# A change to a kernel

A Trainium2 kernel in raw Bass. Each change is traced through the code before it is run; then its result is given, and at the end why.

## The inputs

From the reference program:

~~~python
D_MODEL = 1024
BATCH = 1
SEQ = 2048
DEPTH = 1
N_MIXERS = 3
LN_EPS = 1e-5
NORM_EPS = 1e-6
CONV_K = 4
GDN_HEADS = 8
GDN_DK = 128
GDN_DV = 128
GDN_QK = GDN_HEADS * GDN_DK
GDN_V = GDN_HEADS * GDN_DV
GDN_CHUNK = 64
LRU_WIDTH = D_MODEL
LRU_BLOCKS = 16
LRU_BW = LRU_WIDTH // LRU_BLOCKS
RG_C = 8.0
NSA_HEADS = 16
NSA_GROUPS = 4
NSA_HPG = NSA_HEADS // NSA_GROUPS
NSA_DK = 64
NSA_Q = NSA_HEADS * NSA_DK
NSA_KV = NSA_GROUPS * NSA_DK
CMP_LEN = 32
CMP_STRIDE = 16
CMP_HID = 256
SLC_LEN = 64
N_SEL = 16
WINDOW = 512
Q_BLOCK = 128
N_GROUPS = 4
EXP_PER_GROUP = 8
N_EXPERTS = N_GROUPS * EXP_PER_GROUP
TOP_K = 2
D_EXPERT = 512
EXPERT_BLOCK = 256
NEG = -1e30
BIG = 1e30
kernel_name = 'hybrid_gdn_rglru_nsa_hmoe_trunk'
~~~

The reference program's inputs, by name, type and shape:

~~~text
x: float32 [1, 2048, 1024]
c: float32 [1, 1024]
ada_w: float32 [1, 1024, 6144]
ada_b: float32 [1, 6144]
ln1_g: float32 [1, 1024]
ln1_b: float32 [1, 1024]
ln2_g: float32 [1, 1024]
ln2_b: float32 [1, 1024]
gdn_w_in: float32 [1, 1024, 4112]
gdn_conv_w: float32 [1, 4, 3072]
gdn_a_log: float32 [1, 8]
gdn_dt_bias: float32 [1, 8]
gdn_norm_g: float32 [1, 128]
gdn_w_out: float32 [1, 1024, 1024]
lru_w_in: float32 [0, 1024, 2048]
lru_conv_w: float32 [0, 4, 1024]
lru_conv_b: float32 [0, 1024]
lru_w_a: float32 [0, 16, 64, 64]
lru_b_a: float32 [0, 1024]
lru_w_x: float32 [0, 16, 64, 64]
lru_b_x: float32 [0, 1024]
lru_lambda: float32 [0, 1024]
lru_w_out: float32 [0, 1024, 1024]
nsa_w_in: float32 [0, 1024, 2608]
nsa_pe_k: float32 [0, 32, 64]
nsa_pe_v: float32 [0, 32, 64]
nsa_ck_w1: float32 [0, 2048, 256]
nsa_ck_w2: float32 [0, 256, 64]
nsa_cv_w1: float32 [0, 2048, 256]
nsa_cv_w2: float32 [0, 256, 64]
nsa_w_out: float32 [0, 1024, 1024]
moe_w_grp: float32 [1, 1024, 4]
moe_b_grp: float32 [1, 4]
moe_w_exp: float32 [1, 1024, 32]
moe_b_exp: float32 [1, 32]
moe_w_gate: float32 [1, 32, 1024, 512]
moe_w_up: float32 [1, 32, 1024, 512]
moe_w_down: float32 [1, 32, 512, 1024]
~~~

## The kernel

This version passes the check below. Parts that the changes do not touch are left out, as marked.

~~~python
import concourse.bass as bass
from concourse import mybir
from contextlib import ExitStack
F32 = mybir.dt.float32
F32R = mybir.dt.float32r
I32 = mybir.dt.int32
U32 = mybir.dt.uint32
ALU = mybir.AluOpType
ACT = mybir.ActivationFunctionType
AX = mybir.AxisListType
P = 128
D = 1024
SEQ = 2048
KT = D // P
H = 8
NT = SEQ // P
QT = 4
# ... lines 18 to 20 left out
G, EPG = 4, 8
E = G * EPG
DE = 512
FT = DE // P
TAPS = 4
NSC = 7
def allocators(nc, ctx, phase):
# ... lines 28 to 30 left out
    def sb(name, shape, dtype=F32):
        return ctx.enter_context(nc.sbuf_tensor(f"{phase}_{name}", shape, dtype))
    def ps(name, shape, dtype=F32):
        return ctx.enter_context(nc.psum_tensor(f"{phase}_{name}", shape, dtype))
    def sem(name):
# ... lines 36 to 43 stand in the diff
        cond = sb("cond", [P, KT])
        cond_tanh = sb("cond_tanh", [P, KT])
        ada = [sb(f"ada{i}", [P, KT, D]) for i in range(2)]
        bias_row = sb("bias_row", [1, 6 * D])
# ... lines 48 to 69 left out
        c_loaded, small_loaded, wab_loaded, x_loaded, mod_stored, cols_loaded, hm_stored, sc_stored = (
            sem(n) for n in "c_loaded small_loaded wab_loaded x_loaded mod_stored cols_loaded hm_stored sc_stored".split())
        ada_loaded = [sem("ada_loaded0"), sem("ada_loaded1")]
        (cond_ready, cond_tanh_ready, ident_ready, part_done, part_added, part_fixed, x_transposed, x_mod, hm_hi, hm_lo,
         wab_hi_ready, wab_lo_ready, ab_done, ab_saved, chain, chain_act, cum_done, const_ready) = (
            sem(n) for n in ("cond_ready cond_tanh_ready ident_ready part_done part_added part_fixed x_transposed x_mod "
                             "hm_hi hm_lo wab_hi_ready wab_lo_ready ab_done ab_saved chain chain_act cum_done "
                             "const_ready").split())
# ... lines 78 to 82 left out
        def _(sp):
            with nc.allow_non_contiguous_dma(reason="one value on each partition"):
                sp.dma_start(cond[:], c.rearrange("b (k p) -> p (b k)", p=P)).then_inc(c_loaded, 16)
            for j in range(2):
                sp.dma_start(ada[j][:], ada_v[:, :, j * D:(j + 1) * D]).then_inc(ada_loaded[j], 16)
                if j == 0:
                    sp.dma_start(bias_row[:], ada_b).then_inc(small_loaded, 16)
                    sp.dma_start(dt_row[:], dt_bias.to_broadcast([P, H])).then_inc(small_loaded, 16)
                    sp.dma_start(al_row[:], a_log.to_broadcast([P, H])).then_inc(small_loaded, 16)
# ... lines 92 to 100 left out
            with nc.allow_non_contiguous_dma(reason="one value on each partition"):
# ... lines 102 to 203 left out
        def _(dve):
# ... lines 205 to 243 left out
            nc.vector.tensor_tensor(W(0), a_part, dt_row[:].unsqueeze(1).to_broadcast([P, NT, H]), ALU.add).then_inc(chain, 1)
# ... lines 245 to 271 left out
            nc.vector.tensor_tensor(W(0), W(7), al_row[:].unsqueeze(1).to_broadcast([P, NT, H]), ALU.mult).then_inc(chain, 1)
# ... lines 273 to 290 left out
PRIME = 2
# ... lines 292 to 294 left out
def deltanet_phase(nc, hm_split, gate_scalars, w_in, conv_w, norm_g, mixed):
    with ExitStack() as ctx:
        sb, ps, sem = allocators(nc, ctx, "delta")
# ... lines 298 to 329 left out
        v_beta = sb("v_beta", [P, QW])
        w_neg, v_new, o_norm = expo, sq_k, grow
        o_out = sb("o_out", [P, QW])
# ... lines 333 to 338 stand in the diff
        o_sum = sb("o_sum", [P, QT])
        rq = sb("rq", [P, QT])
        o_s = sb("o_s", [P, 3, QT])
        pa = [ps(f"pa{i}", [P, QW]) for i in range(2)]
        b0, b1, b2, b3, b4, b5 = (ps(f"b{i}", [P, QW]) for i in range(6))
        tiles = lambda t: t[:].rearrange("p (t n) -> p t n", t=QT)
# ... lines 345 to 352 stand in the diff
            primed.append(sem(name))
            return primed[-1]
        def stages(names):
            return [stage(n) for n in names.split()]
        hi_split = stages("hi_split0 hi_split1")
        lo_split = stages("lo_split0 lo_split1")
        projected = stages("projected_q projected_k projected_v projected_z")
# ... lines 360 to 365 left out
        (scal_copied, conv_copied, k_tr, q_tr, v_tr, kk_gram, cum_rows, kq_gram, sq_k_done, sq_q_done, sums_done, eps_done,
         r_done, br_done, brg_done, kend_done, expo_done, decay_exp, decay_masked, grow_done, q_grown_done, br_rows,
         k_beta_done, k_end_done, v_beta_done, attn_done, lower_raw, lower_done) = stages(
            "scal_copied conv_copied k_tr q_tr v_tr kk_gram cum_rows kq_gram sq_k_done sq_q_done sums_done eps_done "
# ... lines 370 to 377 left out
        w_mm, w_done, o_ready, o_sq, o_sum_done, o_c1, o_c2, o_c3, o_c4, o_c5, o_s_done, o_scaled, o_tr, o_done, out_stored = stages(
            "w_mm w_done o_ready o_sq o_sum_done o_c1 o_c2 o_c3 o_c4 o_c5 o_s_done o_scaled o_tr o_done out_stored")
# ... lines 380 to 385 left out
        def through(i):
            return i + 1 + PRIME
        def all_items(eng, item):
            with eng.Fori(0, ITEMS // 2 - 1) as pair:
# ... lines 390 to 394 left out
        def _(sp):
            for s in primed:
                sp.sem_inc(s, PRIME)
            sp.dma_start(scal_all[:].rearrange("p i s t -> p (i s t)"), gate_scalars).then_inc(setup_loaded, 16)
            with nc.allow_non_contiguous_dma(reason="one value on each partition"):
                for c in range(3):
                    for j in range(TAPS):
                        sp.dma_start(conv_all[:, :, c, j],
                                     conv_w[j, c * D:(c + 1) * D].rearrange("(h p) -> p h", p=P)).then_inc(setup_loaded, 16)
# ... lines 404 to 430 stand in the diff
                    load_weights(q * H + h + 2, (h + 2) & (H - 1))
                    store(q * H + h)
            for h in range(H):
# ... lines 434 to 436 left out
            sp.wait_ge(out_stored, 16 * ITEMS + PRIME)
        @block.gpsimd
        def _(pool):
# ... lines 440 to 445 stand in the diff
            pool.wait_ge(consts, 6)
            nc.gpsimd.affine_select(out=ident[:], in_=ident[:], compare_op=ALU.not_equal, fill=1.0, base=0,
                                    pattern=[[-1, P]], channel_multiplier=1).then_inc(consts, 1)
# ... lines 449 to 462 left out
            pool.wait_ge(setup_loaded, 16 * 14)
            nc.gpsimd.tensor_scalar(half_norm_g[:], half_norm_g[:], 0.5, 1.0, ALU.mult, ALU.mult).then_inc(consts, 1)
            def copy_taps(i, par):
                pool.wait_ge(setup_loaded, 16 * 14)
                pool.wait_ge(tap[3][2], through(i - 2))
                nc.gpsimd.tensor_copy(conv_w_item[par][:].rearrange("p c t -> p (c t)"),
                                      conv_all[:, bass.ds(i & (H - 1), 1)].rearrange("p a c t -> p (a c t)")).then_inc(conv_copied, 1)
            def copy_scalars(i, par):
                pool.wait_ge(setup_loaded, 16 * 14)
                pool.wait_ge(o_done, through(i - 2))
                nc.gpsimd.tensor_copy(scal[par][:].rearrange("p s t -> p (s t)"),
                                      scal_all[:, bass.ds(i, 1)].rearrange("p a s t -> p (a s t)")).then_inc(scal_copied, 1)
            def split_low(i, par, j):
                if j == 0:
                    pool.wait_ge(projected[3], through(i - 2))
                pool.wait_ge(w_loaded[j % 2], 64 * (2 * i + j // 2 + 1))
                pool.wait_ge(hi_split[j % 2], 2 * i + j // 2 + 1 + PRIME)
                part = slice(j * PK, (j + 1) * PK)
                nc.gpsimd.tensor_tensor(w_lo[par][:, part].rearrange("p k c n -> p (k c n)"),
                                        w_raw[j % 2][:].rearrange("p k c n -> p (k c n)"),
# ... lines 483 to 492 stand in the diff
                nc.gpsimd.tensor_tensor(r_qk[:], sums[:], half_neg[:], ALU.pow).then_inc(r_done, 1)
                pool.wait_ge(r_done, V)
                pool.wait_ge(scal_copied, V)
# ... lines 496 to 538 left out
        def _(act):
            def split_high(i, par, j):
                act.wait_ge(projected[3], through(i - 2))
                act.wait_ge(lo_split[j % 2], 2 * i + j // 2 + PRIME)
                act.wait_ge(w_loaded[j % 2], 64 * (2 * i + j // 2 + 1))
                nc.scalar.activation(w_hi[par][:, j * PK:(j + 1) * PK].rearrange("p k c n -> p (k c n)"),
                                     w_raw[j % 2][:].rearrange("p k c n -> p (k c n)"), ACT.Copy).then_inc(hi_split[j % 2], 1)
            def evacuate(i, c):
                V = through(i)
                head = bass.ds(i & (H - 1), 1)
# ... lines 549 to 553 left out
                act.wait_ge(projected[c], V)
# ... lines 555 to 560 left out
            def tanh_half(i, c):
# ... lines 562 to 566 left out
                else:
                    act.wait_ge(projected[3], V)
# ... lines 569 to 638 left out
        def _(dve):
# ... lines 640 to 652 left out
            def silu(i, par, c):
# ... lines 654 to 663 left out
                else:
                    dve.wait_ge(o_done, V - 2)
# ... lines 666 to 668 left out
            def merge(i, s):
# ... lines 670 to 675 left out
                nc.vector.tensor_tensor(tiles(prod), tiles(b0), level_mask[:, s, :].unsqueeze(1).to_broadcast([P, QT, P]),
                                        ALU.mult).then_inc(level_pm[s], 1)
            def update(i, s):
                V = through(i)
                if s == 0:
                    dve.wait_ge(level_pm[0], V)
                    dve.wait_ge(level_tr[LEVELS - 1], V - 1)
                    nc.vector.tensor_tensor(tiles(inv), tiles(prod), ident[:].unsqueeze(1).to_broadcast([P, QT, P]),
# ... lines 684 to 696 left out
            def new_state(i, par, t):
                V = through(i)
                S = state[:, bass.ds(i & (H - 1), 1), :].rearrange("p a n -> p (a n)")
# ... lines 700 to 705 left out
            def item(i, par, more, ahead):
# ... lines 707 to 717 left out
                nc.vector.tensor_reduce(sums[:, 1], tiles(sq_k), AX.X, ALU.add)
                dve.wait_ge(sq_q_done, V)
                nc.vector.tensor_reduce(sums[:, 0], tiles(sq_q), AX.X, ALU.add).then_inc(sums_done, 1)
# ... lines 721 to 785 left out
                dve.wait_ge(out_stored, 16 * i + PRIME)
                nc.vector.scalar_tensor_tensor(o_out[:], b2[:], half_norm_g[:], act_z[par][:], ALU.mult, ALU.mult).then_inc(o_done, 1)
# ... lines 788 to 798 left out
        def _(pe):
            def project(i, par, first, end):
                V = through(i)
                half = bass.ds((i >> 3) & 1, 1)
                for step in range(first, end):
                    c, k = divmod(step, KT)
                    if step == 0:
                        for b in range(2):
                            pe.wait_ge(hi_split[b], 2 * i + 2 + PRIME)
                            pe.wait_ge(lo_split[b], 2 * i + 2 + PRIME)
                        pe.wait_ge(hm_loaded, 16 * ((i >> 3) + 1))
# ... lines 810 to 821 left out
                    if k == KT - 1:
                        last.then_inc(projected[c], 1)
            def item(i, par, more, ahead):
# ... lines 825 to 841 left out
                for t in range(QT):
                    last = nc.tensor.matmul(one(b4, t), scal[par][:, LG, t:t + 1].to_broadcast([P, P]), upper[:],
# ... lines 844 to 848 left out
                pe.wait_ge(o_done, V - 1)
# ... lines 850 to 859 left out
                for t in range(QT):
                    last = nc.tensor.matmul(one(b5, t), br[:, t:t + 1].to_broadcast([P, P]), ident[:], start=True, stop=True)
# ... lines 862 to 895 left out
                S = state[:, bass.ds(i & (H - 1), 1), :].rearrange("p a n -> p (a n)")
# ... lines 897 to 917 left out
def mixer_output_phase(nc, mixed, w_out, x, mod_rows, ln1_g, ln1_b, w_grp, w_exp, x_scaled, hf, logits):
    with ExitStack() as ctx:
        sb, ps, sem = allocators(nc, ctx, "mixout")
# ... lines 921 to 923 left out
        gate1, g_row, b_row, scale2, shift2 = (sb(n, [P, D]) for n in "gate1 g_row b_row scale2 shift2".split())
        router_w = sb("router_w", [P, KT, G + E])
# ... lines 926 to 938 left out
        mean_var = [sb(f"mean_var{i}", [P, 2]) for i in range(2)]
        rstd = [sb(f"rstd{i}", [P, 1]) for i in range(2)]
        lg = sb("lg", [P, NT, G + E])
# ... lines 942 to 949 stand in the diff
            "mx_loaded", "x_loaded3_", "x1_stored", "hf_stored"))
        names = ("mx_hi_done mx_lo_done y_done gated summed stat_done aggr_done "
                 "var_eps rstd_done normed x1_g x1_done hf_s hf_done tr_done tr_taken logit_done logit_saved")
        primed = [sem(n) for n in names.split()]
        (mx_hi_done, mx_lo_done, y_done, gated, summed, stat_done, aggr_done,
         var_eps, rstd_done, normed, x1_g, x1_done, hf_s, hf_done, tr_done, tr_taken, logit_done, logit_saved) = primed
# ... lines 956 to 958 left out
        def through(t):
            return t + 1 + PRIME
# ... lines 961 to 964 left out
        def all_tiles(eng, tile):
            with eng.Fori(0, NT // 2 - 2) as pair:
# ... lines 967 to 971 left out
        def _(sp):
            for s in primed:
                sp.sem_inc(s, PRIME)
            for s in (*x1_stored, *hf_stored):
                sp.sem_inc(s, 16)
            def load(q, j):
                t, par = q * QT + j, j % 2
                sp.wait_ge(mx_lo_done, through(t - 2))
                sp.dma_start(mx[par][:].rearrange("p h (a n) -> p a h n", a=1),
                             mixed_v[bass.ds(q, 1), :, :, j * P:(j + 1) * P].rearrange("a p h n -> p a h n")).then_inc(mx_loaded[par], 16)
                sp.wait_ge(summed, through(t - 2))
                sp.dma_start(xt[par][:].rearrange("p (a n) -> p a n", a=1), x_v[bass.ds(q, 1), j].rearrange("a p n -> p a n")).then_inc(x_loaded[par], 16)
            def store(q, j):
                t, par = q * QT + j, j % 2
                sp.wait_ge(x1_done, through(t))
                sp.dma_start(xs_v[bass.ds(q, 1), j].rearrange("a p n -> p a n"), x1[par][:].rearrange("p (a n) -> p a n", a=1)).then_inc(x1_stored[par], 16)
                sp.wait_ge(hf_done, through(t))
                sp.dma_start(hf_v[bass.ds(q, 1), j].rearrange("a p n -> p a n"), hft[par][:].rearrange("p (a n) -> p a n", a=1)).then_inc(hf_stored[par], 16)
# ... lines 990 to 992 left out
            for h in range(2, H):
                sp.wait_ge(wo_lo_done, h - 1)
                sp.dma_start(wo_raw[h % 2][:], w_out[h * P:(h + 1) * P, :]).then_inc(wo_loaded[h % 2], 16)
                if h == 3:
                    for row, src in ((gate1, mod_rows[0:1, 2 * D:3 * D]), (g_row, ln1_g), (b_row, ln1_b),
                                     (scale2, mod_rows[0:1, 4 * D:5 * D]), (shift2, mod_rows[0:1, 3 * D:4 * D])):
                        sp.dma_start(row[:], src.to_broadcast([P, D])).then_inc(rows_loaded, 16)
            sp.dma_start(router_w[:, :, 0:G], w_grp.rearrange("(k p) n -> p k n", p=P)).then_inc(router_loaded, 16)
            sp.dma_start(router_w[:, :, G:], w_exp.rearrange("(k p) n -> p k n", p=P)).then_inc(router_loaded, 16)
# ... lines 1002 to 1005 left out
            with sp.Fori(1, NQ) as q:
# ... lines 1007 to 1013 left out
            sp.dma_start(logits, lg[:].rearrange("p t n -> p (t n)")).then_inc(logits_stored, 16)
            sp.wait_ge(logits_stored, 16)
# ... lines 1016 to 1019 left out
        def _(pool):
# ... lines 1021 to 1030 left out
            pool.wait_ge(rows_loaded, 16 * 5)
            nc.gpsimd.tensor_tensor(nrm[1][:], b_row[:], scale2[:], ALU.mult).then_inc(rows_fixed, 1)
            pool.wait_ge(rows_fixed, 1)
            nc.gpsimd.tensor_tensor(shift2[:], shift2[:], nrm[1][:], ALU.add).then_inc(rows_fixed, 1)
            nc.gpsimd.tensor_tensor(scale2[:], scale2[:], g_row[:], ALU.mult).then_inc(rows_fixed, 1)
            pool.wait_ge(rows_fixed, 3)
            nc.gpsimd.tensor_scalar(g_row[:], g_row[:], ALPHA, 1.0, ALU.mult, ALU.mult).then_inc(rows_fixed, 1)
            nc.gpsimd.tensor_scalar(b_row[:], b_row[:], ALPHA, 1.0, ALU.mult, ALU.mult).then_inc(rows_fixed, 1)
            def tile(t, par, left):
                V = through(t)
                pool.wait_ge(aggr_done, V)
                pool.wait_ge(normed, V - 2)
# ... lines 1043 to 1045 left out
                pool.wait_ge(normed, V)
# ... lines 1047 to 1053 left out
        def _(act):
# ... lines 1055 to 1064 left out
            def tile(t, par, left):
# ... lines 1066 to 1072 left out
                nc.scalar.copy(lg[:, bass.ds(t, 1), :].rearrange("p a n -> p (a n)"), pl[:, 0:G + E]).then_inc(logit_saved, 1)
            all_tiles(act, tile)
        @block.vector
        def _(dve):
# ... lines 1077 to 1083 left out
            dve.wait_ge(rows_loaded, 16 * 5)
            dve.wait_ge(rows_fixed, 5)
            def tile(t, par, left):
# ... lines 1087 to 1091 left out
                dve.wait_ge(normed, V - 2)
                nc.vector.tensor_tensor(halves(res[par]), py[par][:], halves(gate1), ALU.mult).then_inc(gated, 1)
                dve.wait_ge(gated, V)
                dve.wait_ge(x_loaded[par], loaded(t, par))
                nc.vector.scalar_tensor_tensor(res[par][:], xt[par][:], ALPHA, res[par][:], ALU.mult, ALU.add).then_inc(summed, 1)
                dve.wait_ge(summed, V)
# ... lines 1098 to 1107 stand in the diff
                dve.wait_ge(x1_g, V - 2)
                nc.vector.tensor_scalar(nrm[par][:], res[par][:], mean_var[par][:, 0:1], rstd[par][:], ALU.subtract, ALU.mult).then_inc(normed, 1)
                dve.wait_ge(normed, V)
                dve.wait_ge(x1_stored[par], stored(t - 2, par))
# ... lines 1112 to 1116 left out
        def _(pe):
# ... lines 1118 to 1132 left out
            pe.wait_ge(router_loaded, 32)
            def tile(t, par, left):
# ... lines 1135 to 1144 left out
                for k in range(KT):
                    last = nc.tensor.matmul(pl[:, 0:G + E], hf_t[:, k * P:(k + 1) * P], router_w[:, k, :], start=(k == 0), stop=(k == KT - 1))
                last.then_inc(logit_done, 1)
            all_tiles(pe, tile)
NBLK = 64
NA = 2 * NT
def routing_phase(nc, logits, b_grp, b_exp, slot_token, choice_row, choice_gate, block_ends):
    with ExitStack() as ctx:
        sb, ps, sem = allocators(nc, ctx, "route")
        lg = sb("lg4", [P, NT, G + E])
        bias = sb("bias4", [P, G + E])
# ... lines 1156 to 1160 left out
        steps128 = sb("steps128", [P, NBLK])
        strict = sb("strict", [P, P])
        ones = sb("ones4", [P, P])
        g_top, g_sum, g_prob, v_top, m1, m2, ed, den = (
            sb(n, [P, NT]) for n in "g_top g_sum g_prob v_top m1 m2 ed den".split())
# ... lines 1166 to 1174 left out
        hot_sum = sb("hot_sum", [P, NT, E])
        totals = sb("totals", [P, NT, E])
        carry = sb("carry", [P, NT, E])
        rank = sb("rank", [P, NT, E])
        count = sb("count", [P, E])
        over = sb("over", [P, E, NT])
        ends = [sb(f"ends{i}", [P, E]) for i in range(2)]
        blocks = sb("blocks", [P, E])
        base = sb("base", [P, E])
        weighted = sb("weighted", [P, 2, NT, E])
        slot = sb("slot", [P, NA])
        past = sb("past", [P, NA, NBLK])
# ... lines 1187 to 1189 left out
        blk_tok = sb("blk_tok", [P, NA, NBLK])
        gates = sb("gates", [P, 2, NT])
        rows_i = sb("rows_i", [P, NA], I32)
        slots_i = sb("slots_i", [P, NBLK], I32)
        ends_i = sb("ends_i", [1, E + 2], I32)
# ... lines 1195 to 1197 left out
        loaded, consts, const_f, group_ready, group_exp, gap_ready, gap_exp, hot_ready, counted, slots_ready, placed, step, stored = (
            sem(n) for n in "loaded4 consts4 const_f group_ready group_exp gap_ready gap_exp hot_ready counted slots_ready placed step4 stored4".split())
        block = ctx.enter_context(nc.Block())
        @block.sync
        def _(sp):
            sp.dma_start(lg[:].rearrange("p t n -> p (t n)"), logits).then_inc(loaded, 16)
            sp.dma_start(bias[:, 0:G], b_grp.to_broadcast([P, G])).then_inc(loaded, 16)
            sp.dma_start(bias[:, G:], b_exp.to_broadcast([P, E])).then_inc(loaded, 16)
# ... lines 1206 to 1221 left out
        def _(pe):
# ... lines 1223 to 1228 left out
            for a in range(NA):
                last = nc.tensor.matmul(p_slot[:, 0:NBLK], off_hot[:, a, :], blk_tok[:, a, :], start=(a == 0), stop=(a == NA - 1))
# ... lines 1231 to 1238 left out
        def _(dve):
# ... lines 1240 to 1243 left out
            nc.vector.tensor_scalar(steps128[:], lane[:, 0:NBLK], float(P), float(P), ALU.mult, ALU.add).then_inc(const_f, 1)
# ... lines 1245 to 1247 left out
            nc.vector.tensor_tensor(lg[:], lg[:], bias[:].unsqueeze(1).to_broadcast([P, NT, G + E]), ALU.add).then_inc(step, 1)
# ... lines 1249 to 1253 left out
            nc.vector.tensor_tensor(g_val[:], lg[:, :, 0:G], g_top[:].unsqueeze(2).to_broadcast([P, NT, G]), ALU.subtract).then_inc(group_ready, 1)
# ... lines 1255 to 1263 left out
            def first_hot(out, eq, top, width, n):
                dve.wait_ge(step, n)
                nc.vector.tensor_tensor(eq[:], eq[:], prefer[:, EPG - width:].unsqueeze(1).to_broadcast([P, NT, width]), ALU.mult).then_inc(step, 1)
# ... lines 1267 to 1269 left out
                nc.vector.tensor_tensor(out[:], eq[:], top[:].unsqueeze(2).to_broadcast([P, NT, width]), ALU.is_equal).then_inc(step, 1)
# ... lines 1271 to 1273 left out
            nc.vector.tensor_tensor(picked[:], lg[:, :, G:].rearrange("p t (g e) -> p t g e", g=G),
                                    g_hot[:].unsqueeze(3).to_broadcast([P, NT, G, EPG]), ALU.mult).then_inc(step, 1)
# ... lines 1276 to 1279 left out
            for c, (src, m) in enumerate(((el, m1), (el2, m2))):
# ... lines 1281 to 1284 left out
                nc.vector.tensor_tensor(e_val[:], src[:], m[:].unsqueeze(2).to_broadcast([P, NT, EPG]), ALU.is_equal).then_inc(step, 1)
# ... lines 1286 to 1293 left out
            for c in range(2):
                nc.vector.tensor_tensor(hot[:, c], g_hot[:].unsqueeze(3).to_broadcast([P, NT, G, EPG]),
                                        e_hot[c][:].unsqueeze(2).to_broadcast([P, NT, G, EPG]), ALU.mult).then_inc(step, 1)
# ... lines 1297 to 1325 left out
            nc.vector.tensor_tensor(over[:], count[:].unsqueeze(2).to_broadcast([P, E, NT]),
                                    steps128[:, 0:NT].unsqueeze(1).to_broadcast([P, E, NT]), ALU.is_gt).then_inc(step, 1)
# ... lines 1328 to 1332 left out
            nc.vector.tensor_scalar(ends[0][:], blocks[:], 1.0, None, ALU.add).then_inc(step, 1)
            n += 1
            dve.wait_ge(step, n)
            nc.vector.tensor_copy(blocks[:], ends[0][:]).then_inc(step, 1)
            n += 1
            for r in range(5):
                s, a, b = 1 << r, ends[r % 2], ends[1 - r % 2]
                dve.wait_ge(step, n)
                nc.vector.tensor_copy(b[:, 0:s], a[:, 0:s]).then_inc(step, 1)
                nc.vector.tensor_tensor(b[:, s:], a[:, s:], a[:, 0:E - s], ALU.add).then_inc(step, 1)
                n += 2
            end = ends[1]
# ... lines 1345 to 1353 left out
            nc.vector.tensor_tensor(rank[:], rank[:], base[:].unsqueeze(1).to_broadcast([P, NT, E]), ALU.add).then_inc(step, 1)
            n += 1
            dve.wait_ge(step, n)
            nc.vector.tensor_tensor(weighted[:], hots, rank[:].unsqueeze(1).to_broadcast([P, 2, NT, E]), ALU.mult).then_inc(step, 1)
# ... lines 1358 to 1363 left out
            nc.vector.tensor_tensor(past[:], slot[:].unsqueeze(2).to_broadcast([P, NA, NBLK]),
                                    steps128[:].unsqueeze(1).to_broadcast([P, NA, NBLK]), ALU.is_ge).then_inc(step, 1)
# ... lines 1366 to 1371 left out
            nc.vector.tensor_tensor(blk_tok[:], blk[:].unsqueeze(2).to_broadcast([P, NA, NBLK]),
                                    lane[:, 0:NBLK].unsqueeze(1).to_broadcast([P, NA, NBLK]), ALU.is_equal).then_inc(step, 1)
            n += 2
            dve.wait_ge(step, n)
            nc.vector.tensor_tensor(off_hot[:], off[:].unsqueeze(2).to_broadcast([P, NA, P]),
                                    lane[:].unsqueeze(1).to_broadcast([P, NA, P]), ALU.is_equal).then_inc(slots_ready, 1)
            b4 = blk_tok[:].rearrange("p (c t) b -> p c t b", c=2)
            nc.vector.tensor_tensor(b4, b4, token[:].unsqueeze(1).unsqueeze(3).to_broadcast([P, 2, NT, NBLK]), ALU.mult).then_inc(slots_ready, 1)
            dve.wait_ge(placed, 1)
            nc.vector.tensor_copy(slots_i[:], p_slot[:, 0:NBLK]).then_inc(step, 1)
# ... lines 1382 to 1391 left out
QUARTER = DE // 2
YROWS = (NBLK + 1) * P
def expert_phase(nc, hf, slot_token, block_ends, mod_rows, w_gate, w_up, w_down, y_rows):
    with ExitStack() as ctx:
        sb, ps, sem = allocators(nc, ctx, "expert")
# ... lines 1397 to 1403 left out
        hid = sb("hid", [P, DE])
        hid_hi = sb("hid_hi", [P, FT, P], F32R)
        hid_lo = sb("hid_lo", [P, FT, P], F32R)
        y_out = sb("y_out", [P, D])
        gate2 = sb("gate2", [P, D])
# ... lines 1409 to 1422 stand in the diff
        two = lambda name: [sem(f"{name}{i}") for i in range(2)]
        x_tr, x_hi_done, x_lo_done = two("x_tr"), two("x_hi_done"), two("x_lo_done")
        silu_done, hid_done, hid_tr, hid_hi_done, hid_lo_done = (
            two("silu_done"), two("hid_done"), two("hid_tr"), two("hid_hi_done"), two("hid_lo_done"))
        index_copied, gathered, up_done, down_done, y_scaled, y_stored = (
            sem(n) for n in "index_copied gathered up_done down_done y_scaled y_stored".split())
        primed = [*hi_made, *lo_made, *x_tr, *x_hi_done, *x_lo_done, *silu_done, *hid_done, *hid_tr, *hid_hi_done,
                  *hid_lo_done, index_copied, up_done, down_done, y_scaled]
# ... lines 1431 to 1433 left out
        def through(b):
            return b + 1 + PRIME
        def scaled(b):
            return b + 2 + PRIME
        def made(e):
            return 2 * e + 2 + PRIME
        def slot(u, k):
            return (SLABS * u + k) % RING
        def bounds(eng, e):
            first = eng.value_load(ends[0:1, bass.ds(e + 1, 1)], min_val=0, max_val=NBLK - 1)
            end = eng.value_load(ends[0:1, bass.ds(e + 2, 1)], min_val=1, max_val=NBLK - 1)
            return first, end
        def all_experts(eng, expert):
            with eng.Fori(0, E // UNROLL - 1) as a:
                for u in range(UNROLL):
                    expert(a * UNROLL + u, u, True)
            for u in range(UNROLL):
                expert(E - UNROLL + u, u, u < UNROLL - 1)
        def splits(eng, pairs, split):
            def ahead(e, u, first):
                eng.wait_ge(down_done, first + PRIME)
                for i in pairs:
                    if 2 * i < AHEAD:
                        split(e, u, i)
            def behind(e, u, end):
                eng.wait_ge(up_done, end + PRIME)
                for i in pairs:
                    if 2 * i >= AHEAD:
                        split(e, u, i)
# ... lines 1463 to 1466 left out
        def _(sp):
            for s in primed:
                sp.sem_inc(s, PRIME)
            sp.sem_inc(y_stored, 16)
            sp.dma_start(ends[:], block_ends).then_inc(ends_loaded, 16)
            sp.dma_start(table[:, 0:NBLK], slot_token).then_inc(table_loaded, 16)
            sp.dma_start(gate2[:], mod_rows[0:1, 5 * D:].to_broadcast([P, D])).then_inc(gate2_loaded, 16)
            with sp.Fori(0, E // UNROLL) as a:
                for u in range(UNROLL):
                    for i in range(PAIRS):
                        sp.wait_ge(hi_made[i], 2 * (a * UNROLL + u) + PRIME)
                        sp.wait_ge(lo_made[i], 2 * (a * UNROLL + u) + PRIME)
                        if i < UP_KT:
                            for s in range(2):
                                sp.dma_start(raw[i][:, :, s * DE:(s + 1) * DE].rearrange("p (a k) n -> p a k n", a=1),
                                             up_v[s][bass.ds(a, 1), u, :, 2 * i:2 * i + 2, :].rearrange("a p k n -> p a k n")
                                             ).then_inc(w_loaded[i], 16)
                        else:
                            k = 2 * (i - UP_KT)
# ... lines 1486 to 1502 stand in the diff
                pool.wait_ge(hi_made[i], made(e))
                for j in range(2):
                    k = slot(u, 2 * i + j)
# ... lines 1506 to 1512 stand in the diff
            pool.wait_ge(x_tr[1], through(0))
            gather(1)
            pool.wait_ge(ends_loaded, 16)
            for i in POOL_PAIRS:
                split(0, 0, i)
            def expert(e, u, more):
# ... lines 1519 to 1521 left out
                with pool.Fori(first, end) as b:
# ... lines 1523 to 1525 left out
                if more:
                    behind(e + 1, (u + 1) % UNROLL, end)
            all_experts(pool, expert)
            last = pool.value_load(ends[0:1, E + 1:E + 2], min_val=1, max_val=NBLK - 1)
            pool.wait_ge(gathered, 16 * (last + 2))
            pool.wait_ge(y_stored, 16 * last + 32)
        @block.scalar
        def _(act):
            def split(e, u, i):
                act.wait_ge(w_loaded[i], loaded(e, i))
                for j in range(2):
                    nc.scalar.copy(w_hi[:, slot(u, 2 * i + j), :], raw[i][:, j, :]).then_inc(hi_made[i], 1)
            ahead, behind = splits(act, range(PAIRS), split)
# ... lines 1539 to 1542 left out
            def store(b):
                act.wait_ge(y_scaled, scaled(b - 1))
                act.dma_start(y_rows[bass.ds(b * P, P), :], y_out[:]).then_inc(y_stored, 16)
            for i in range(PAIRS):
                split(0, 0, i)
                if i == 0:
                    round_x(0)
            act.wait_ge(ends_loaded, 16)
            def expert(e, u, more):
# ... lines 1552 to 1554 left out
                with act.Fori(first, end) as b:
# ... lines 1556 to 1568 left out
            last = act.value_load(ends[0:1, E + 1:E + 2], min_val=1, max_val=NBLK - 1)
            store(last)
        @block.vector
        def _(dve):
            def split(e, u, i):
                dve.wait_ge(w_loaded[i], loaded(e, i))
                for j in range(2):
                    dve.wait_ge(hi_made[i], made(e) - 1 + j)
                    k = slot(u, 2 * i + j)
                    nc.vector.tensor_tensor(w_lo[:, k, :], raw[i][:, j, :], w_hi[:, k, :].bitcast(F32), ALU.subtract).then_inc(lo_made[i], 1)
            pairs = [i for i in range(PAIRS) if i not in POOL_PAIRS]
            ahead, behind = splits(dve, pairs, split)
# ... lines 1581 to 1590 left out
            nc.vector.memset(p_y[:, 0:QW], 0.0).then_inc(y_cleared, 1)
            nc.vector.memset(p_y[:, QW:], 0.0).then_inc(y_cleared, 1)
            for i in pairs:
                split(0, 0, i)
                if i == 0:
                    low_x(0)
            dve.wait_ge(y_cleared, 2)
            dve.wait_ge(gate2_loaded, 16)
            dve.wait_ge(ends_loaded, 16)
            def expert(e, u, more):
# ... lines 1601 to 1603 left out
                with dve.Fori(first, end) as b:
# ... lines 1605 to 1618 left out
            last = dve.value_load(ends[0:1, E + 1:E + 2], min_val=1, max_val=NBLK - 1)
            scale_y(last - 1)
        @block.tensor
        def _(pe):
            def transpose_x(n):
                for k in range(QT):
                    last = nc.tensor.transpose(p_x[n][:, k * P:(k + 1) * P], x_tok[:, (n * QT + k) * P:(n * QT + k + 1) * P], ident[:])
                last.then_inc(x_tr[n], 1)
            def transpose_hid(n):
# ... lines 1628 to 1634 stand in the diff
            pe.wait_ge(ends_loaded, 16)
            def expert(e, u, more):
                first, end = bounds(pe, e)
                with pe.Fori(first, end) as b:
# ... lines 1639 to 1641 left out
                    for k in range(KT):
# ... lines 1643 to 1645 left out
                        for s, (a, w) in enumerate(((x_hi, w_hi), (x_hi, w_lo), (x_lo, w_hi))):
                            for n, out in enumerate((p_gate, p_up)):
                                last = nc.tensor.matmul(out[:], a[:, k, :], w[:, slot(u, k), n * DE:(n + 1) * DE],
# ... lines 1649 to 1668 left out
def combine_phase(nc, y_rows, choice_row, choice_gate, x_scaled, ln2_g, ln2_b, out):
    with ExitStack() as ctx:
        sb, ps, sem = allocators(nc, ctx, "combine")
# ... lines 1672 to 1683 left out
        stats = sb("stats6", [P, 2, 6])
        mean_var = pairs("mean_var6", [P, 2])
        rstd = pairs("rstd6", [P, 1])
# ... lines 1687 to 1692 stand in the diff
        names = ("idx_copied gate_copied first_scaled second_added x_added stat_done6 aggr_done6 var_eps6 "
                 "rstd_done6 mean_scaled shift_done normed6 g_done b_done")
        primed = [sem(n) for n in names.split()]
        (idx_copied, gate_copied, first_scaled, second_added, x_added, stat_done, aggr_done, var_eps, rstd_done,
         mean_scaled, shift_done, normed, g_done, b_done) = primed
        x_v, out_v = (a.rearrange("(q t p) d -> q t p d", p=P, t=2) for a in (x_scaled, out))
        block = ctx.enter_context(nc.Block())
        def through(t):
            return t + 1 + PRIME
        def arrived(t, par):
            return 8 * (t - par) + 16
        def all_tiles(eng, tile):
            with eng.Fori(0, NT // 2) as pair:
# ... lines 1706 to 1708 left out
        def _(sp):
            for s in primed:
                sp.sem_inc(s, PRIME)
            for s in out_stored:
                sp.sem_inc(s, 16)
            sp.dma_start(rows[:], choice_row).then_inc(rows_loaded, 16)
            sp.dma_start(gates[:], choice_gate).then_inc(rows_loaded, 16)
            sp.dma_start(g_row[:], ln2_g.to_broadcast([P, D])).then_inc(vec_loaded, 16)
            sp.dma_start(b_row[:], ln2_b.to_broadcast([P, D])).then_inc(vec_loaded, 16)
            def tile(t, par, pair):
                sp.wait_ge(x_added, through(t - 2))
                sp.dma_start(xt[par][:].rearrange("p (a n) -> p a n", a=1), x_v[bass.ds(pair, 1), par].rearrange("a p n -> p a n")).then_inc(x_loaded[par], 16)
            all_tiles(sp, tile)
        @block.gpsimd
        def _(pool):
# ... lines 1724 to 1726 left out
            pool.wait_ge(rows_loaded, 32)
            pool.wait_ge(vec_loaded, 32)
            def gather(t, par):
                pool.wait_ge(second_added, through(t - 2))
                for c in range(2):
# ... lines 1732 to 1740 stand in the diff
            gather(0, 0)
            gather(1, 1)
            def inverse_std(t, par):
                V = through(t)
                pool.wait_ge(aggr_done, V)
                pool.wait_ge(normed, V - 2)
# ... lines 1747 to 1753 left out
            with pool.Fori(0, NT // 2 - 1) as pair:
# ... lines 1755 to 1763 left out
        def _(act):
            act.wait_ge(rows_loaded, 32)
# ... lines 1766 to 1769 left out
            def store(t, par, pair):
                act.wait_ge(b_done, through(t))
                act.dma_start(out_v[bass.ds(pair, 1), par].rearrange("a p n -> p a n"), o[par][:].rearrange("p (a n) -> p a n", a=1)).then_inc(out_stored[par], 16)
            def normalise(t, par):
                V = through(t)
                act.wait_ge(shift_done, V)
                act.wait_ge(out_stored[par], arrived(t, par))
                nc.scalar.activation(o[par][:], res[par][:], ACT.Identity, bias=shift[par][:], scale=rstd[par][:]).then_inc(normed, 1)
# ... lines 1778 to 1780 left out
            with act.Fori(0, NT // 2 - 1) as pair:
# ... lines 1782 to 1790 left out
            act.wait_ge(out_stored[0], 8 * NT + 16)
            act.wait_ge(out_stored[1], 8 * NT + 16)
        @block.vector
        def _(dve):
            dve.wait_ge(vec_loaded, 32)
            def scale_rows(t, par):
                V = through(t)
                dve.wait_ge(normed, V)
                nc.vector.tensor_tensor(o[par][:], o[par][:], g_row[:], ALU.mult).then_inc(g_done, 1)
            def tile(t, par, pair):
# ... lines 1801 to 1804 left out
                dve.wait_ge(normed, V - 2)
                nc.vector.scalar_tensor_tensor(res[par][:], y[1][par][:], gate[par][:, 1:2], y[0][par][:], ALU.mult, ALU.add).then_inc(second_added, 1)
                dve.wait_ge(x_loaded[par], arrived(t, par))
                dve.wait_ge(second_added, V)
                nc.vector.tensor_tensor(res[par][:], res[par][:], xt[par][:], ALU.add).then_inc(x_added, 1)
                dve.wait_ge(x_added, V)
# ... lines 1811 to 1820 stand in the diff
                dve.wait_ge(shift_done, V - 1)
                nc.vector.tensor_scalar(shift_m[:], mean_var[par][:, 0:1], rstd[par][:], None, ALU.mult).then_inc(mean_scaled, 1)
                dve.wait_ge(mean_scaled, V)
                nc.vector.tensor_scalar(shift[par][:], shift_m[:], -1.0, None, ALU.mult).then_inc(shift_done, 1)
            tile(0, 0, 0)
            with dve.Fori(0, NT // 2 - 1) as pair:
# ... lines 1827 to 1833 left out
def layer(nc, x, c, ada_w, ada_b, ln1_g, ln1_b, ln2_g, ln2_b, w_in, conv_w, a_log, dt_bias, norm_g, w_out,
# ... lines 1835 to 1843 left out
    logits = scratch("logits", (P, NT * (G + E)))
    slot_token = scratch("slot_token", (P, NBLK), I32)
    choice_row = scratch("choice_row", (P, NA), I32)
    choice_gate = scratch("choice_gate", (P, NA))
    block_ends = scratch("block_ends", (1, E + 2), I32)
    y_rows = scratch("y_rows", (YROWS, D))
# ... lines 1850 to 1853 left out
    expert_phase(nc, hf, slot_token, block_ends, mod_rows, w_gate, w_up, w_down, y_rows)
    combine_phase(nc, y_rows, choice_row, choice_gate, x_scaled, ln2_g, ln2_b, out)
def kernel(**inputs):
# ... lines 1857 to 1870 left out
    for name, a in named.items():
# ... lines 1872 to 1877 left out
~~~

## The check

Each version is built for the chip and then run in the instruction-level simulator with its race detector on. The run must end, and the outputs must be finite and agree with the reference within bounds. A version can fail by a data race, a semaphore race, a deadlock, NaN or inf, wrong values, a read of memory that it has not written, or a refusal by the build. The simulator fills memory that was never written with NaN and refuses most reads of bytes that still belong to an earlier tile. The race detector takes semaphore waits and drains, with what follows from them, as order. Queue order serves between TensorE's matmuls and transposes, except in the row-tile case below; on another engine it does not order a compute instruction's write after an earlier compute instruction's read, whatever the distance. It also counts as data races, when nothing orders them, two engines on one PSUM bank and 32-partition quadrant, reads included; two matmuls from different row tiles of one tiling mode into one bank and quadrant; and two Pool instructions in which different Q7 cores both read or both write the same 16 partitions, the cores being counted from each operand's start partition. A wait on an engine's compute instruction covers its earlier compute instructions. Most reads of SBUF or PSUM bytes last written under another tensor's name are refused, padding included.

## Change 1, to the kernel above

~~~diff
--- before.py
+++ after.py
@@ -36,8 +36,6 @@
         sems.append(nc.alloc_semaphore(f"{phase}_{name}"))
         return sems[-1]
     return sb, ps, sem
-def in_register(eng, value):
-    return value if isinstance(value, int) else eng.snap(value)
 def conditioning_phase(nc, c, x, ada_w, ada_b, w_in, a_log, dt_bias, mod_rows, hm_split, gate_scalars):
     with ExitStack() as ctx:
         sb, ps, sem = allocators(nc, ctx, "cond")
@@ -333,6 +331,7 @@
         sums = sb("sums", [P, 2, QT])
         r_qk = sb("r_qk", [P, 2, QT])
         half_neg = sb("half_neg", [P, 2, QT])
+        four_eps = sb("four_eps", [P, 2, QT])
         br = sb("br", [P, QT])
         brg = sb("brg", [P, QT])
         kend_s = sb("kend_s", [P, QT])
@@ -345,8 +344,8 @@
         one = lambda t, i: t[:, i * P:(i + 1) * P]
         per_tile = lambda s: s.unsqueeze(2).to_broadcast([P, QT, P])
         LG, BETA, EG, EKD, ETOT, CUM, HBETA = range(NSC)
-        plain = "hm_loaded w_loaded0 w_loaded1 setup_loaded consts".split()
-        hm_loaded, w_loaded0, w_loaded1, setup_loaded, consts = (sem(n) for n in plain)
+        plain = "hm_loaded w_loaded0 w_loaded1 setup_loaded consts passed".split()
+        hm_loaded, w_loaded0, w_loaded1, setup_loaded, consts, passed = (sem(n) for n in plain)
         w_loaded = (w_loaded0, w_loaded1)
         primed = []
         def stage(name):
@@ -404,27 +403,24 @@
                 sp.dma_start(half_norm_g[:], norm_g.rearrange("a p -> p a")).then_inc(setup_loaded, 16)
             def load_weights(i, head):
                 for j in range(SPLIT_PIECES):
-                    pieces = in_register(sp, 2 * i + (j // 2) + PRIME)
-                    sp.wait_ge(out_stored, PRIME)
-                    sp.wait_ge(hi_split[j % 2], pieces)
-                    sp.wait_ge(lo_split[j % 2], pieces)
+                    sp.wait_ge(hi_split[j % 2], 2 * i + (j // 2) + PRIME)
+                    sp.wait_ge(lo_split[j % 2], 2 * i + (j // 2) + PRIME)
+                    sp.sem_inc(passed, 1)
                     for c in range(4):
                         sp.dma_start(w_raw[j % 2][:, :, c, :],
                                      w_cols[:, j * PK:(j + 1) * PK, bass.ds(head * P + c * D, P)]).then_inc(w_loaded[j % 2], 16)
             def store(i):
-                done = in_register(sp, through(i))
-                sp.wait_ge(out_stored, PRIME)
-                sp.wait_ge(o_done, done)
+                sp.wait_ge(o_done, through(i))
+                sp.sem_inc(passed, 1)
                 sp.dma_start(mixed[bass.ds(i, 1)].rearrange("a p w -> p (a w)"), o_out[:]).then_inc(out_stored, 16)
             hm_f = hm[:].bitcast(F32)
             sp.dma_start(hm_f[:, 0], hm_split[0]).then_inc(hm_loaded, 16)
             load_weights(0, 0)
             load_weights(1, 1)
             with sp.Fori(0, NQ - 1) as q:
-                loads, items = in_register(sp, 16 * (q + 1)), in_register(sp, H * q + PRIME)
-                sp.wait_ge(out_stored, PRIME)
-                sp.wait_ge(hm_loaded, loads)
-                sp.wait_ge(projected[3], items)
+                sp.wait_ge(hm_loaded, 16 * (q + 1))
+                sp.wait_ge(projected[3], H * q + PRIME)
+                sp.sem_inc(passed, 1)
                 sp.dma_start(hm_f[:, bass.ds((q + 1) & 1, 1)].rearrange("p a s k w -> p (a s k w)"),
                              hm_split[bass.ds(q + 1, 1)].rearrange("a p s k w -> p (a s k w)")).then_inc(hm_loaded, 16)
                 with sp.Fori(0, H) as h:
@@ -440,6 +436,7 @@
             nc.gpsimd.memset(ident[:], 0.0).then_inc(consts, 1)
             nc.gpsimd.memset(upper[:], 1.0).then_inc(consts, 1)
             nc.gpsimd.memset(half_neg[:], -0.5).then_inc(consts, 1)
+            nc.gpsimd.memset(four_eps[:], 4e-6)
             nc.gpsimd.memset(state[:], 0.0).then_inc(consts, 1)
             nc.gpsimd.memset(halo[:], 0.0).then_inc(consts, 1)
             nc.gpsimd.memset(level_mask[:], -1.0).then_inc(consts, 1)
@@ -483,10 +480,9 @@
                                         w_hi[par][:, part].bitcast(F32).rearrange("p k c n -> p (k c n)"),
                                         ALU.subtract).then_inc(lo_split[j % 2], 1)
             def item(i, par, more, ahead):
-                V = in_register(pool, through(i))
-                pool.wait_ge(consts, 3)
+                V = through(i)
                 pool.wait_ge(sums_done, V)
-                nc.gpsimd.tensor_scalar(sums[:], sums[:], 1.0, 4e-6, ALU.mult, ALU.add).then_inc(eps_done, 1)
+                nc.gpsimd.tensor_tensor(sums[:], sums[:], four_eps[:], ALU.add).then_inc(eps_done, 1)
                 pool.wait_ge(eps_done, V)
                 pool.wait_ge(o_c1, V - 1)
                 pool.wait_ge(lower_raw, V - 1)
@@ -942,8 +938,8 @@
         py = [ps(f"py{i}", [P, 2, QW]) for i in range(2)]
         pt = ps("pt", [P, 2, QW])
         pl = ps("pl", [P, QW])
-        consts, rows_loaded, rows_fixed, router_loaded, logits_stored = (
-            sem(n) for n in "consts3 rows_loaded rows_fixed router_loaded logits_stored".split())
+        consts, passed, rows_loaded, rows_fixed, router_loaded, logits_stored = (
+            sem(n) for n in "consts3 passed3 rows_loaded rows_fixed router_loaded logits_stored".split())
         wo_loaded = [sem("wo_loaded0"), sem("wo_loaded1")]
         wo_hi_done, wo_lo_done = sem("wo_hi_done"), sem("wo_lo_done")
         mx_loaded, x_loaded, x1_stored, hf_stored = ([sem(f"{n}{i}") for i in range(2)] for n in (
@@ -1098,10 +1094,9 @@
                 dve.wait_ge(aggr_done, V - 1)
                 for b in range(2):
                     nc.vector.bn_stats(stats[:, b, :], res[par][:, b * QW:(b + 1) * QW]).then_inc(stat_done, 1)
-                before, both = in_register(dve, V - 2), in_register(dve, 2 * (t + 1) + PRIME)
-                dve.wait_ge(rows_fixed, 5)
-                dve.wait_ge(normed, before)
-                dve.wait_ge(stat_done, both)
+                dve.wait_ge(normed, V - 2)
+                dve.wait_ge(stat_done, 2 * (t + 1) + PRIME)
+                dve.sem_inc(passed, 1)
                 nc.vector.bn_aggr(mean_var[par][:], stats[:]).then_inc(aggr_done, 1)
                 dve.wait_ge(rstd_done, V)
                 dve.wait_ge(hf_s, V - 2)
@@ -1409,14 +1404,15 @@
         ident = sb("ident5", [P, P])
         table = sb("table", [P, NBLK + 1], I32)
         ends = sb("ends5", [1, E + 2], I32)
+        zeros = sb("zeros", [P, DE])
         index = sb("index5", [P, 1], I32)
         p_gate = ps("p_gate", [P, DE])
         p_up = ps("p_up", [P, DE])
         p_x = [ps(f"p_x{i}", [P, QW]) for i in range(2)]
         p_hid = [ps(f"p_hid{i}", [P, QW]) for i in range(2)]
         p_y = ps("p_y", [P, D])
-        consts, y_cleared, table_loaded, ends_loaded, gate2_loaded = (
-            sem(n) for n in "consts5 y_cleared table_loaded ends_loaded gate2_loaded".split())
+        consts, passed, zeros_stored, y_cleared, table_loaded, ends_loaded, gate2_loaded = (
+            sem(n) for n in "consts5 passed5 zeros_stored y_cleared table_loaded ends_loaded gate2_loaded".split())
         w_loaded = [sem(f"w_loaded5_{i}") for i in range(PAIRS)]
         hi_made = [sem(f"hi_made{i}") for i in range(PAIRS)]
         lo_made = [sem(f"lo_made{i}") for i in range(PAIRS)]
@@ -1486,17 +1482,26 @@
                             sp.dma_start(raw[i][:].rearrange("p (a k) n -> p a k n", a=1),
                                          down_v[bass.ds(a, 1), u, :, k:k + 2, :].rearrange("a p k n -> p a k n")
                                          ).then_inc(w_loaded[i], 16)
+            sp.wait_ge(consts, 3)
+            sp.wait_ge(ends_loaded, 16)
+            last = sp.value_load(ends[0:1, E + 1:E + 2], min_val=1, max_val=NBLK - 1)
+            with sp.Fori(last + 1, NBLK + 1) as b:
+                sp.dma_start(y_rows[bass.ds(b * P, P), :].rearrange("p (r n) -> p r n", n=DE),
+                             zeros[:].unsqueeze(1).to_broadcast([P, D // DE, DE])).then_inc(zeros_stored, 16)
+            with sp.Fori(0, last + 1):
+                sp.sem_inc(zeros_stored, 16)
+            sp.wait_ge(zeros_stored, 16 * (NBLK + 1))
         @block.gpsimd
         def _(pool):
             nc.gpsimd.memset(ident[:], 0.0).then_inc(consts, 1)
-            pool.wait_ge(consts, 1)
+            nc.gpsimd.memset(zeros[:], 0.0).then_inc(consts, 1)
+            pool.wait_ge(consts, 2)
             nc.gpsimd.affine_select(out=ident[:], in_=ident[:], compare_op=ALU.not_equal, fill=1.0, base=0,
                                     pattern=[[-1, P]], channel_multiplier=1).then_inc(consts, 1)
             def gather(b):
                 nc.gpsimd.tensor_copy(index[:], table[:, bass.ds(b, 1)]).then_inc(index_copied, 1)
-                copied = in_register(pool, through(b))
-                pool.wait_ge(table_loaded, 16)
-                pool.wait_ge(index_copied, copied)
+                pool.wait_ge(index_copied, through(b))
+                pool.sem_inc(passed, 1)
                 nc.gpsimd.indirect_dma_start(x_tok[:], None, hf, bass.IndirectOffsetOnAxis(ap=index[:].bitcast(U32), axis=0)).then_inc(gathered, 16)
             def split(e, u, i):
                 pool.wait_ge(w_loaded[i], loaded(e, i))
@@ -1506,7 +1511,7 @@
                     nc.gpsimd.tensor_tensor(w_lo[:, k, :], raw[i][:, j, :], w_hi[:, k, :].bitcast(F32), ALU.subtract).then_inc(lo_made[i], 1)
             ahead, behind = splits(pool, POOL_PAIRS, split)
             nc.gpsimd.memset(table[:, NBLK:], 0).then_inc(consts, 1)
-            pool.wait_ge(consts, 3)
+            pool.wait_ge(consts, 4)
             pool.wait_ge(table_loaded, 16)
             gather(0)
             pool.wait_ge(gathered, 16)
@@ -1628,7 +1633,7 @@
                 for k in range(2):
                     last = nc.tensor.transpose(p_hid[n][:, k * P:(k + 1) * P], hid[:, (2 * n + k) * P:(2 * n + k + 1) * P], ident[:])
                 last.then_inc(hid_tr[n], 1)
-            pe.wait_ge(consts, 2)
+            pe.wait_ge(consts, 3)
             pe.wait_ge(gathered, 16)
             transpose_x(0)
             transpose_x(1)
@@ -1687,6 +1692,7 @@
         shift = pairs("shift6", [P, 1])
         o = pairs("o6", [P, D])
         shift_m = sb("shift_m6", [P, 1])
+        pool_passed, dve_passed = sem("pool_passed"), sem("dve_passed")
         consts, rows_loaded, vec_loaded = (sem(n) for n in "consts6 rows_loaded6 vec_loaded6".split())
         y_gathered = [[sem(f"y_gathered{c}_{i}") for i in range(2)] for c in range(2)]
         x_loaded, out_stored = ([sem(f"{n}{i}") for i in range(2)] for n in ("x_loaded6_", "out_stored6_"))
@@ -1732,9 +1738,8 @@
                     nc.gpsimd.tensor_copy(index[c][par][:], rows[:, bass.ds(t + c * NT, 1)]).then_inc(idx_copied, 1)
                 nc.gpsimd.tensor_copy(gate[par][:].rearrange("p (c a) -> p c a", a=1),
                                       gates[:].rearrange("p (c t) -> p c t", c=2)[:, :, bass.ds(t, 1)]).then_inc(gate_copied, 1)
-                copied = in_register(pool, 2 * t + 2 + PRIME)
-                pool.wait_ge(rows_loaded, 32)
-                pool.wait_ge(idx_copied, copied)
+                pool.wait_ge(idx_copied, 2 * t + 2 + PRIME)
+                pool.sem_inc(pool_passed, 1)
                 for c in range(2):
                     nc.gpsimd.indirect_dma_start(y[c][par][:], None, y_rows,
                                                  bass.IndirectOffsetOnAxis(ap=index[c][par][:].bitcast(U32), axis=0)).then_inc(y_gathered[c][par], 16)
@@ -1811,10 +1816,9 @@
                 dve.wait_ge(aggr_done, V - 1)
                 for h in range(2):
                     nc.vector.bn_stats(stats[:, h, :], res[par][:, h * QW:(h + 1) * QW]).then_inc(stat_done, 1)
-                before, both = in_register(dve, V - 2), in_register(dve, 2 * t + 2 + PRIME)
-                dve.wait_ge(vec_loaded, 32)
-                dve.wait_ge(shift_done, before)
-                dve.wait_ge(stat_done, both)
+                dve.wait_ge(shift_done, V - 2)
+                dve.wait_ge(stat_done, 2 * t + 2 + PRIME)
+                dve.sem_inc(dve_passed, 1)
                 nc.vector.bn_aggr(mean_var[par][:], stats[:]).then_inc(aggr_done, 1)
                 dve.wait_ge(rstd_done, V)
                 dve.wait_ge(mean_scaled, V - 1)
~~~

### Trace

1. Hunks, in order.
 - `in_register` is deleted.
 - Delta: `four_eps` [P,2,QT] and semaphore `passed` are added.
 - Delta SP: the snapped waits and the `out_stored >= PRIME` waits go; expression waits plus `sem_inc(passed, 1)` replace them in `load_weights`, `store` and the q loop.
 - Delta Pool: a memset of `four_eps` without an increment is added; the epsilon add becomes `tensor_tensor`; `V` is an expression; the `consts >= 3` wait goes.
 - Mixout: `passed3` is added; the DVE waits before `bn_aggr` are rewritten and the `rows_fixed` wait goes.
 - Expert: `zeros` [P,DE], `passed5` and `zeros_stored` are added; SP gets a zero-fill of `y_rows`; `consts` thresholds become 2, 4 and 3; the `gather` wait is rewritten.
 - Combine: `pool_passed` and `dve_passed` are added; two wait groups are rewritten.

2. Delta SP: is any order lost? Removed are `sp.wait_ge(out_stored, PRIME)` and the snaps. SP itself primes `out_stored` in `for s in primed`, so that wait was met from the start and ordered nothing. The data waits keep their values. For i=0, j=0 both splits wait for PRIME=2; for i=1, j=2 the value is 2+1+2=5; for the last item, i=31, j=0, it is 64. `store(0)` still waits for `o_done >= 3`. In the q loop `hm_loaded >= 16*(q+1)` and `projected[3] >= 8q+2` stay. Both waits stand ahead of `sem_inc` and the DMA in one instruction stream, so the DMA cannot be issued before them.

3. `passed`: can an increment meet a wrong wait? No printed line waits on `passed`, `passed3`, `passed5`, `pool_passed` or `dve_passed`, and none is in a `primed` list. Each is bumped by one engine only. No wait value moves because of them. Allocation and clearing of semaphores stand partly in left-out lines; the new ones come through the same `sem` function.

4. `four_eps`: who writes it before the first read? `nc.gpsimd.memset(four_eps[:], 4e-6)` carries no increment, which raises the question of an unordered Pool write and Pool read. The increments of `consts` are `ident` 1, `upper` 2, `half_neg` 3, `state` 4, `halo` 5, `level_mask` 6. `pool.wait_ge(consts, 6)` therefore needs the later `state` memset, and a wait on an engine's compute instruction covers its earlier compute instructions. `item` runs after that wait. The Trainium skill's GPSIMD page warns that consecutive Pool instructions are no barrier between Q7 cores; here a semaphore wait lies between, and both operands start at partition 0.

5. The arithmetic: before, `sums*1.0 + 4e-6`; now `sums + four_eps`. Shapes [P,2,QT] agree, all operands are fp32 in SBUF, and Pool may run it. `eps_done` still gets one increment per item, and `pool.wait_ge(eps_done, V)` follows. `sums_done >= V` still precedes the in-place write. The removed `consts >= 3` guarded `half_neg`, which the setup wait for 6 covers. Values are unchanged.

6. Mixout DVE: the removed `rows_fixed >= 5` is already waited for before `tile`. `normed >= V-2` and `stat_done >= 2*(t+1)+PRIME` stay: t=0 gives 4, after two `bn_stats`; t=15 gives 34, after 32. `bn_aggr` comes after both in the stream. `dve.sem_inc` does not touch its data.

7. Expert `consts`: `ident` 1, `zeros` 2, `affine_select` 3, table memset 4. Pool waits for 2 before `affine_select`, so `ident` is complete. PE waits for 3, which takes in the identity, as 2 did before. Pool waits for 4 before `gather(0)`, covering the table's last column. Could the table memset supply the third count before `affine_select` ends? It is the later Pool instruction, whose completion covers the earlier ones. Any other `consts` wait in left-out lines is not visible.

8. Expert `gather`: the dropped `table_loaded >= 16` is waited for ahead of `gather(0)`. `index_copied >= through(b)` gives 3 for b=0 and 4 for b=1, one copy each. The indirect DMA still follows its index copy.

9. Zero-fill extents. The last ACT store goes to block `last`; Pool's `y_stored` target of `16*last + 32`, less the 16 primed, makes last+1 stores, blocks 0..last. SP fills last+1..64. For last=40: blocks 41..64, 24 DMAs, then 41 increments of 16: 24+41=65, and 65*16=1040 = `16 * (NBLK + 1)`. For last=63: one DMA at row 8192, ending at 8320 = `YROWS`; plus 64 increments gives 65. For last=1: 63+2=65. The wait is exactly met, with no deadlock and no surplus.

10. Zero-fill order and race. `zeros` is memset before `consts` reaches 3, which SP waits for; `ends` is guarded by `ends_loaded >= 16` before `value_load`. Destination blocks are disjoint from ACT's. Many DMAs share `zeros_stored`: the Trainium skill's DMA page warns that an intermediate count does not tell which bytes have landed, but this wait needs every increment. The source repeats `zeros` with step 0, which that page permits; the destination names each element once. The shape [128,2,512] matches on both sides. SP arrives here after its weight loop, whose `hi_made`/`lo_made` waits do not depend on the fill, so no cycle forms.

11. Space: `zeros` adds 2048 bytes per partition and `four_eps` adds 32 bytes. RING, `x_tok` and other sizes are left out, so the expert total cannot be formed; this stays the open risk.

12. Combine: Pool's `rows_loaded >= 32` and DVE's `vec_loaded >= 32` are both waited for at setup. `idx_copied >= 2t+2+2` is 4 for t=0 and 34 for t=15, two copies a tile. `shift_done >= V-2` and `stat_done >= 2t+4` remain before `bn_aggr`. Filled blocks only add written rows; valid rows keep their data.

13. Weighing: every removed wait is vacuous or repeated earlier, and every new buffer is written under its own name before reading. The riskiest new access is SP's write of `y_rows`; `with sp.Fori(last + 1, NBLK + 1)` keeps it clear of ACT's stores, and the 1040 count closes its completion. Unseen remain the expert phase's SBUF total, and how the builder takes expression waits next to `sem_inc`. The forecast is a pass.

Verdict before the run: it passes the check (chance of passing: 82 in 100).

### Result

The version passed the check.

## Why change 1 passed

A near version was refused by the build:

~~~text
negative_wait: it waits on a semaphore against a negative constant, or a register that may be negative, for which a chip waits for ever: leave such a wait out: ['Pool_tmp_6880']
loaded_wait: it waits on a semaphore against a value that is loaded from memory and that nothing bounds; a chip waits for ever on a negative one: load it with value_load(min_val=, max_val=), which asserts them, or wait against max(value, 0): ['Pool_tmp_6880']
~~~

From that version to this one:

~~~diff
--- before.py
+++ after.py
@@ -1489,4 +1489,7 @@
                 sp.dma_start(y_rows[bass.ds(b * P, P), :].rearrange("p (r n) -> p r n", n=DE),
                              zeros[:].unsqueeze(1).to_broadcast([P, D // DE, DE])).then_inc(zeros_stored, 16)
+            with sp.Fori(0, last + 1):
+                sp.sem_inc(zeros_stored, 16)
+            sp.wait_ge(zeros_stored, 16 * (NBLK + 1))
         @block.gpsimd
         def _(pool):
@@ -1532,5 +1535,4 @@
             pool.wait_ge(gathered, 16 * (last + 2))
             pool.wait_ge(y_stored, 16 * last + 32)
-            pool.wait_ge(zeros_stored, 16 * (NBLK - last))
         @block.scalar
         def _(act):
~~~

The place most easily broken is the wait that ends the zero-fill. SP stores blocks `last + 1` to `NBLK`, that is `NBLK - last` DMAs, a count known only from `block_ends`. The near version waited for it on Pool with `pool.wait_ge(zeros_stored, 16 * (NBLK - last))`. The build refused that wait twice over, on `Pool_tmp_6880`: its register may be negative, and its value is loaded from memory and, as the checker sees it, unbounded. This holds although `last` is loaded with `max_val=NBLK - 1`, which keeps the true value at 16 or more. That the subtraction defeats the bound is likely; the message does not say so. The rule comes from the message.

This version makes the target a constant. `with sp.Fori(0, last + 1):` adds 16 for each block that is not zero-filled, so (64 - last) + (last + 1) = 65 increments of 16 meet `sp.wait_ge(zeros_stored, 16 * (NBLK + 1))`, 1040, exactly when every DMA has landed. The neighbouring Pool waits, `16 * (last + 2)` and `16 * last + 32`, add to `last` and stand in the passing version. ACT's stores end at block `last`, so the fill shares no row with them.

On a chip. No chip run of this version is shown, and a pass in the simulator leaves that open.

The trace in hindsight. The forecast was right. Steps 9 and 10 decided it: 24+41, 1+64 and 63+2 each give 65, and 65*16 = 1040. Step 9 counted the constant target right, but the trace never asked why the count was padded to a constant, and so did not name the refusal of a wait whose register may be negative. The remaining expression waits, such as `2 * i + (j // 2) + PRIME` and `V - 2`, were left as a doubt about the builder in step 13; the run settles that they are accepted. It also settles the space doubt of step 11, where the expert total rested on left-out sizes. Step 7 noted that other `consts` waits may stand in left-out lines; the pass shows no fault there.

To carry over. When a wait target is computed from a value loaded from memory, check that the builder can see it is not negative, above all where the loaded value is subtracted. Where the count is padded to a constant, add up both loops at the smallest and largest value.
